# A change to a kernel

A Trainium2 kernel in raw Bass. Each change is traced through the code before it is run; then its result is given, and at the end why.

## The inputs

From the reference program:

~~~python
D_MODEL = 1024
BATCH = 1
SEQ = 512
DEPTH = 2
HEAD_DIM = 64
N_DIFF = 4
DIFF_V = 2 * HEAD_DIM
N_FOX = 8
N_SB = 8
N_BRANCH = 3
D_FF = 2816
Q_BLOCK = 128
EPS = 1e-6
SUBLN_EPS = 1e-5
A_QK = N_DIFF * 2 * HEAD_DIM
W_A = N_DIFF * DIFF_V
W_B = N_FOX * HEAD_DIM
W_C = N_SB * HEAD_DIM
IN_SIZES = (A_QK, A_QK, W_A, W_B, W_B, W_B, N_FOX, W_C, W_C, W_C, N_BRANCH * D_MODEL)
N_IN = 9 * 512 + N_FOX + N_BRANCH * D_MODEL
kernel_name = "hybrid_diff_fox_stickbreak_macaron"
_drawn_inputs = setup_inputs
def setup_inputs(seed: int = 0) -> dict:
    key = jax.random.key(seed)
    ks = jax.random.split(key, 24)
    f32 = jnp.float32
    def nrm(k, shape, fan_in):
        return jax.random.normal(k, shape, f32) * fan_in ** -0.5
    def gain(k, shape):
        return 1.0 + 0.05 * jax.random.normal(k, shape, f32)
    return {
        "x": jax.random.normal(ks[0], (BATCH, SEQ, D_MODEL), f32),
        "ffn1_norm": gain(ks[1], (DEPTH, D_MODEL)),
        "ffn1_w1": nrm(ks[2], (DEPTH, D_MODEL, D_FF), D_MODEL),
        "ffn1_w3": nrm(ks[3], (DEPTH, D_MODEL, D_FF), D_MODEL),
        "ffn1_w2": nrm(ks[4], (DEPTH, D_FF, D_MODEL), D_FF),
        "mix_norm": gain(ks[5], (DEPTH, D_MODEL)),
        "w_in": nrm(ks[6], (DEPTH, D_MODEL, N_IN), D_MODEL),
        "forget_bias": jax.random.uniform(ks[7], (DEPTH, N_FOX), f32, 1.0, 4.0),
        "diff_lq1": 0.1 * jax.random.normal(ks[8], (DEPTH, HEAD_DIM), f32),
        "diff_lk1": 0.1 * jax.random.normal(ks[9], (DEPTH, HEAD_DIM), f32),
        "diff_lq2": 0.1 * jax.random.normal(ks[10], (DEPTH, HEAD_DIM), f32),
        "diff_lk2": 0.1 * jax.random.normal(ks[11], (DEPTH, HEAD_DIM), f32),
        "diff_subln": gain(ks[12], (DEPTH, DIFF_V)),
        "proj_a": nrm(ks[13], (DEPTH, W_A, D_MODEL), W_A),
        "proj_b": nrm(ks[14], (DEPTH, W_B, D_MODEL), W_B),
        "proj_c": nrm(ks[15], (DEPTH, W_C, D_MODEL), W_C),
        "w_out": nrm(ks[16], (DEPTH, D_MODEL, D_MODEL), D_MODEL),
        "ffn2_norm": gain(ks[17], (DEPTH, D_MODEL)),
        "ffn2_w1": nrm(ks[18], (DEPTH, D_MODEL, D_FF), D_MODEL),
        "ffn2_w3": nrm(ks[19], (DEPTH, D_MODEL, D_FF), D_MODEL),
        "ffn2_w2": nrm(ks[20], (DEPTH, D_FF, D_MODEL), D_FF),
        "final_norm": gain(ks[21], (D_MODEL,)),
    }
def setup_inputs(seed=0):
    import zlib
    import numpy as np
    out = dict(_drawn_inputs(seed))
    spreads = {}
    factors = {'diff_lq1': 3.531, 'diff_lk2': 3.203}
    for name, (base, spread) in spreads.items():
        noise = np.random.default_rng([zlib.crc32(name.encode()), seed]).standard_normal(out[name].shape)
        drawn = base * np.exp(spread * noise) if base else spread * noise
        out[name] = __import__('jax').numpy.asarray(drawn.astype(out[name].dtype))
    for name, factor in factors.items():
        out[name] = (out[name] * factor).astype(out[name].dtype)
    return out
~~~

## The kernel

This version passes the check below. Parts that the changes do not touch are left out, as marked.

~~~python
from contextlib import ExitStack, contextmanager
import math
import numpy as np
import concourse.bass as bass
from concourse import mybir
F32 = mybir.dt.float32
F32R = mybir.dt.float32r
BF16 = mybir.dt.bfloat16
F16 = mybir.dt.float16
ACT = mybir.ActivationFunctionType
ALU = mybir.AluOpType
AX_X = mybir.AxisListType.X
P = 128
D_MODEL, SEQ, DEPTH, D_FF = 1024, 512, 2, 2816
HEAD = 64
N_DIFF, N_FOX, N_SB = 4, 8, 8
EPS, SUBLN_EPS = 1e-6, 1e-5
ND = D_MODEL // P
# ... lines 19 to 25 left out
UNIT = 8
SLOTS = 3
QK_TILES = 18
RAWS = SLOTS + 1
# ... lines 30 to 41 left out
PIECES = 7
# ... lines 43 to 49 left out
V_COLS = 3 * 2 * SEQ
GAINS = 3 * DEPTH + 1
P_GAIN = 0
P_SUBLN = P_GAIN + GAINS * ND
P_FB = P_SUBLN + DEPTH
P_WF = P_FB + DEPTH
P_END = P_WF + DEPTH * ND * N_FOX
C_IDENT, C_ONES, C_SEL = 0, P, 2 * P
# ... lines 58 to 64 stand in the diff
GROUPS = (LATE[:4], LATE[4:8])
PLAIN_DOWN = (0, 1, *range(2, NF - 2, 2), *LATE[8:-1], NF - 2, NF - 1)
# ... lines 67 to 70 left out
LANDINGS = tuple(1 + DEPTH * (2 * (UP_UNITS // RAWS + DOWN_UNITS // RAWS) + HEAD_UNITS * NT // SLOTS + TAIL_UNITS // SLOTS
# ... lines 72 to 81 left out
    def next(self, n=1):
        self.n += n
        return self.n
class Counts:
    def __init__(self, eng, sems):
        self.eng = eng
        self.reg, self.more, self.base = {}, {}, {}
        for s in sems:
            self.reg[s] = eng.alloc_register(f"count_{len(self.reg)}_{eng.engine}".replace(".", "_"))
            eng.reg_mov(self.reg[s], 0)
            self.more[s], self.base[s] = 0, 0
    def value(self, sem, ahead=0):
        if self.base[sem] is None:
            self.base[sem] = self.eng.snap(self.reg[sem])
        return self.base[sem] + (self.more[sem] + ahead)
    def skip(self, sem, n=1):
        self.more[sem] += n
    def next(self, sem, n=1):
        self.more[sem] += n
        return self.value(sem)
    def peek(self, sem, n=1):
        return self.value(sem, n)
    def fold(self):
        for s, n in self.more.items():
            if n:
                self.eng.reg_add(self.reg[s], self.reg[s], n)
            self.more[s] = 0
            self.base[s] = None
    def read(self):
        for s in self.reg:
            self.base[s] = None
    @contextmanager
    def turns(self, first, last):
        self.fold()
        with self.eng.Fori(first, last) as i:
            self.read()
            yield i
            self.fold()
        self.read()
def trunk(nc, x, stream, params, lambdas, const, const_r, const_b, out):
    ctx = ExitStack()
    with ctx:
        def sb(name, cols, dt=F32):
            return ctx.enter_context(nc.sbuf_tensor(name, [P, cols], dt))
# ... lines 126 to 130 left out
        QK = 2 * O_LO
        PT_HI = QK + QK_TILES * SEQ
        PT_LO = PT_HI + PT_SIZE
        AREA = PT_LO + PT_SIZE
# ... lines 135 to 140 left out
        w_hi = sb("w_hi", PIECES * SEQ, F32R)
        w_lo_whole, w_lo = sb_two("w_lo", PIECES * SEQ)
        rstd = sb("rstd", SEQ)
        area_whole, area = sb_two("area", AREA)
        v_area_whole, v_area = sb_two("v_area", V_COLS)
        o_rest = w_raw[:, SLOTS * UNIT * P:SLOTS * UNIT * P + SEQ]
        o_whole = w_raw[:, SLOTS * UNIT * P + SEQ:RAWS * UNIT * P]
        scratch, scratch_r = sb_two("scratch", 8 * SEQ)
        bias_l = w_lo_whole[:, (PIECES - 1) * SEQ:]
        base_l = sb("base_l", SEQ, F16)
# ... lines 151 to 156 stand in the diff
        stat = sb("stat", 24)
        ident, ones = (cst[:, c:c + P] for c in (C_IDENT, C_ONES))
        def g_hi(f):
            return area[:, f * 2 * SEQ:f * 2 * SEQ + SEQ]
        def g_lo(f):
            return area[:, f * 2 * SEQ + SEQ:(f + 1) * 2 * SEQ]
        def half(hd):
            return slice(hd * HEAD, (hd + 1) * HEAD)
# ... lines 165 to 172 left out
        def k_bias(branch, hd):
            return qk_tile(branch * 8 + 6 + hd)
        run_rounded = q_rest(0, 0)
# ... lines 176 to 180 left out
        def tile(k):
            return scratch[:, k * SEQ:(k + 1) * SEQ]
# ... lines 183 to 192 left out
        def token_sum(which, k, tail=False):
# ... lines 194 to 204 left out
        def whole(which, k, tail=False):
# ... lines 206 to 257 left out
        def piece_source(n, units, tail=False):
            if n == 2:
                return third_place(tail)
            which, part = ((0, 0), (1, 0), None, (0, 1), (0, 0), (0, 1), (1, 1))[n]
# ... lines 262 to 278 left out
            return tile((7, 2, 3)[k])
        def first_square(d):
# ... lines 281 to 286 stand in the diff
            return w[:, (k * UNIT + b) * P:(k * UNIT + b + 1) * P]
        def sem(name):
            return ctx.enter_context(nc.semaphore(name))
# ... lines 290 to 294 left out
        const_set = sem("const_set")
        zeros_set = sem("zeros_set")
        landed = [sem(f"landed{k}") for k in range(RAWS)]
        sum_set = sem("sum_set")
        snap_set = sem("snap_set")
        w_hi_set = sem("w_hi_set")
        w_set = sem("w_set")
        unit_done = sem("unit_done")
        vec_done = sem("vec_done")
        act_done = sem("act_done")
        pads_set = sem("pads_set")
# ... lines 306 to 311 stand in the diff
        rstd_set = sem("rstd_set")
        gate_in = sem("gate_in")
        gate_out = sem("gate_out")
        hid_set = sem("hid_set")
        g_hi_set = sem("g_hi_set")
        g_set = sem("g_set")
        g_part_set = sem("g_part_set")
        lam_in = sem("lam_in")
        lam_out = sem("lam_out")
# ... lines 321 to 326 stand in the diff
        qk_hi_set = sem("qk_hi_set")
        qk_set = sem("qk_set")
# ... lines 329 to 338 left out
        beta_set = sem("beta_set")
# ... lines 340 to 358 left out
        block = ctx.enter_context(nc.Block())
        @block.sync
        def _(sp):
# ... lines 362 to 456 left out
            for k in range(SLOTS):
                sp.wait_ge(landed[k], 16 * LANDINGS[k])
        @block.gpsimd
        def _(pool):
            pool.memset(area[:, 0:SEQ].bitcast(F32), 0.0).then_inc(warm_set, 1)
            pool.memset(masks[:, P:MASK_ZEROS + (NQ - 1) * P], 0.0).then_inc(zeros_set, 1)
            for layer in range(DEPTH):
                pool.wait_ge(forget_mm, layer + 1)
                pool.memset(q_rest(2, 0)[half(1), :].bitcast(F32), 0.0).then_inc(pads_set, 1)
                pool.wait_ge(pads_set, 4 * layer + 1)
                pool.memset(q_rest(2, 1)[half(0), :].bitcast(F32), 0.0).then_inc(pads_set, 1)
                for n, part in enumerate((PT_HI, PT_LO)):
                    pool.wait_ge(pads_set, 4 * layer + 2 + n)
                    zeros = area[:, part + PT_OFF[-1] - P:part + PT_OFF[-1]]
# ... lines 471 to 477 stand in the diff
                pe.matmul(dst, hi, x_hi, start=start, stop=False, **kw)
                pe.matmul(dst, hi, x_lo, start=False, stop=False, **kw)
                return pe.matmul(dst, lo, x_hi, start=False, stop=stop, **kw)
            def u(k):
                return u_hi[:, k * SEQ:(k + 1) * SEQ], u_lo[:, k * SEQ:(k + 1) * SEQ]
            def u_unit(bank, k, part=(0, UNIT), first=False):
                if part[0] == 0:
                    pe.wait_ge(w_set, c.next(w_set))
                for b in range(*part):
                    if first:
                        pe.wait_ge(u_set, c.next(u_set))
# ... lines 489 to 497 stand in the diff
                    at = (n if at_place is None else at_place) * SEQ + k * P
                    last = three(dst, w_hi[:, at:at + P], w_lo[:, at:at + P], *x(k), start=start and k == 0,
                                 stop=k == 3, skip_group_check=True)
                last.then_inc(unit_done, 1)
            def hidden_pair(s, first=False):
                pe.wait_ge(hid_set, c.next(hid_set, 2 if first else 1))
                pair(banks(s), first)
            def pair(of, first=False, tail=False):
                both, late, across = (half_bank(b) for b in of)
                product(0, both, lambda k: tokens(FIRST, k), True)
                if first:
                    pe.wait_ge(u_set, c.next(u_set, 4))
                product(1, across, lambda k: token_sum(ACROSS, k, tail), True)
                pe.wait_ge(snap_set, c.next(snap_set))
                if first:
                    pe.wait_ge(u_set, c.next(u_set, 4))
                product(2, both, lambda k: token_sum(TURNED, k, tail), False)
                product(3, late, lambda k: tokens(SECOND_LATE, k), True)
                pe.wait_ge(snap_set, c.next(snap_set, 2))
                if first:
                    pe.wait_ge(u_set, c.next(u_set, 8))
# ... lines 519 to 532 left out
            def down_pair(n):
                of = down_banks(n % 2)
                first, second = (ps[:, b, :] for b in of[:2])
# ... lines 536 to 539 left out
                else:
                    pe.wait_ge(h_set, c.peek(h_set, 0))
                    c.skip(h_set, 2)
                def pieces_set():
                    if n == 0:
                        pe.wait_ge(g_part_set, c.next(g_part_set, 4))
# ... lines 546 to 551 left out
                pe.wait_ge(snap_set, c.next(snap_set))
# ... lines 553 to 555 left out
                product(3, first[:, left], lambda k: hidden_half(1, k, 0), False, place(3))
                pe.wait_ge(snap_set, c.next(snap_set, 2))
                pieces_set()
                product(4, sums, lambda k: hidden_sum(SECOND, k), False, place(4))
                product(5, first[:, right], lambda k: hidden_half(1, k, 1), False, place(5))
                pieces_set()
# ... lines 562 to 573 stand in the diff
                    u_unit(2 * f + 1, (2 * f + 1) % SLOTS).then_inc(unit_done, 1)
                hidden_pair(0, first=True)
                with c.turns(0, (NF - PLAIN - 1) // 2) as _i:
                    hidden_pair(1)
                    hidden_pair(0)
                c.skip(hid_set, 2)
                pe.wait_ge(rstd_set, c.next(rstd_set))
                for n in range(ND // 2):
# ... lines 582 to 593 stand in the diff
                pe.wait_ge(rows_set, c.next(rows_set))
                if hd == 0:
# ... lines 596 to 598 left out
                for i in range(NQ):
                    n, m = max(WIDE, (i + 1) * P), slice(i * P, (i + 1) * P)
                    dst = ps[:, SB0 + i, 0:n]
# ... lines 602 to 642 left out
            def stick_scores(hd):
# ... lines 644 to 646 left out
                for i in range(NQ):
                    n, m = max(WIDE, (i + 1) * P), slice(i * P, (i + 1) * P)
                    dst = ps[:, SB0 + i, 0:n]
# ... lines 650 to 654 left out
            def unit(k, first_block=0, end=UNIT, first=False, before=True):
                if first_block == 0 and (k > 1 or k == 0 and before):
                    pe.wait_ge(staged, c.next(staged, 1 if k else 2))
                last = u_unit(k % 2, k % SLOTS, (first_block, end), first)
                if end == UNIT:
                    last.then_inc(unit_done, 1)
# ... lines 661 to 673 left out
            def heads(before):
                if before:
                    rest_of_tile(unit)
                    unit(2)
                    turn_probs(0)
                    unit(3, 0, 3)
                    weighted_whole()
                    unit(3, 3, 5)
# ... lines 682 to 696 stand in the diff
                unit(4, 3, 6)
                turn_values(0)
                turn_probs(0)
                unit(4, 6)
                unit(5, 0, 4)
                weighted(2, 0, before)
# ... lines 703 to 760 left out
            def tail():
# ... lines 762 to 782 left out
                for d in range(2):
                    pe.wait_ge(h_set, c.next(h_set))
                    pe.wait_ge(w_set, c.next(w_set))
                    out_blocks(d, range(UNIT - 1))
                for d in range(2):
                    out_blocks(d, (UNIT - 1,)).then_inc(unit_done, 1)
                for d in range(2, ND):
                    pe.wait_ge(h_set, c.next(h_set))
                    pe.wait_ge(w_set, c.next(w_set))
                    out_blocks(d, range(UNIT)).then_inc(unit_done, 1)
                c.skip(tail_read, 12 + 5 * (ND // 2 - 1))
# ... lines 794 to 810 stand in the diff
            return stat[:, 8 + 4 * buf + i:9 + 4 * buf + i]
        def inverse(buf, i):
# ... lines 813 to 819 stand in the diff
            return prob[buf][:, Q_OFF[i]:Q_OFF[i] + (i + 1) * P]
        def kept_after(i):
            return prob[1][:, Q_OFF[i] + 1:Q_OFF[i] + (i + 1) * P + (i > 0)]
        def half_tile(hd):
            return ps[:, AUX, :].rearrange("p (j e) -> p j e", j=NQ)[:, :, hd * HEAD:(hd + 1) * HEAD]
        def half_val(branch, hd, part):
            at = HEAD * (hd ^ part)
# ... lines 827 to 833 stand in the diff
                return act.activation(dst, src, ACT.Copy)
            def split(k, after=1, raw=None, blocks=UNIT):
                raw = k if raw is None else raw
                if after:
                    act.wait_ge(unit_done, c.next(unit_done, after))
                act.wait_ge(landed[raw], c.next(landed[raw], 16))
                hi(w_hi[:, k * UNIT * P:(k * UNIT + blocks) * P], w_raw[:, raw * UNIT * P:(raw * UNIT + blocks) * P]
                   ).then_inc(w_hi_set, 1)
            def u_part(at, gain):
                act.activation(u_hi[:, bass.ds(at, SEQ)], h[:, bass.ds(at, SEQ)], ACT.Copy, scale=times(gain)
                               ).then_inc(u_hi_set, 1)
            def follow(at, gain):
# ... lines 846 to 851 stand in the diff
                act.activation(rstd[:], ps[:, 7, :], ACT.Ln, bias=cst[:, C_EPS:C_EPS + 1],
                               scale=1.0 / D_MODEL).then_inc(act_done, 1)
                act.wait_ge(act_done, c.next(act_done))
                act.activation(rstd[:], rstd[:], ACT.Exp, scale=-0.5).then_inc(rstd_set, 1)
            def silu(t):
                act.wait_ge(gate_in, c.next(gate_in))
                act.activation(t, t, ACT.Silu).then_inc(gate_out, 1)
            def hidden_hi(at):
                act.wait_ge(hid_set, c.next(hid_set))
                hi(area[:, bass.ds(at, SEQ)], area_whole[:, bass.ds(at + SEQ, SEQ)]).then_inc(g_hi_set, 1)
            def scaled(k, gain, tail=False):
                act.activation(whole(SCALED, k, tail), h_half(k, 1), ACT.Copy, scale=times(gain)).then_inc(u_hi_set, 1)
            def across_hi(k, tail=False):
                act.wait_ge(sum_set, c.next(sum_set))
                hi(token_sum(ACROSS, k, tail)[0], whole(DIFF, k, tail)).then_inc(u_hi_set, 1)
            def turned_sum_hi(k, tail=False):
                act.wait_ge(sum_set, c.next(sum_set, 1 if k else 5))
                hi(token_sum(TURNED, k, tail)[0], whole(OWN, k, tail)).then_inc(u_hi_set, 1)
            def all_sum_hi(k, tail=False):
                act.wait_ge(sum_set, c.next(sum_set))
                hi(token_sum(ALL, k, tail)[0], whole(LAST, k, tail)).then_inc(u_hi_set, 1)
# ... lines 873 to 937 left out
            def down_hi(n, at, gain):
# ... lines 939 to 969 left out
                act.wait_ge(unit_done, c.next(unit_done, 2))
# ... lines 971 to 973 left out
                follow(at, gain)
# ... lines 975 to 986 stand in the diff
                across_hi(3)
# ... lines 988 to 1025 left out
                c.fold()
                for n in range(ND // 2):
# ... lines 1028 to 1054 stand in the diff
                    src = tile(k % 2)[half(hd), :]
                    if which == 0:
                        hi(q_twice(branch, hd)[half(1 - hd), :], src)
                        last = hi(q_twice(branch, hd)[half(hd), :], src)
                    else:
                        last = hi(k_both(branch, hd)[half(hd), :], src)
                        if branch != 2:
                            last = hi(k_bias(branch, hd)[half(hd), :], src)
                last.then_inc(qk_hi_set, 1)
# ... lines 1064 to 1069 left out
            def turned_hi(j):
                if j == 0:
                    act.wait_ge(probs_turned, c.next(probs_turned))
                hi(keys(PT_HI, j), ps[:, SB0 + j, 0:(NQ - j) * P]).then_inc(pt_hi_set, 1)
# ... lines 1074 to 1123 left out
            def heads(t, before):
                if before:
# ... lines 1126 to 1131 left out
                    qk_hi(2, 2, 1)
                    output_square()
                    split(2)
# ... lines 1135 to 1151 stand in the diff
                turned_hi(0)
                turned_hi(1)
# ... lines 1154 to 1156 left out
                qk_hi(1, 0, 3, 2)
# ... lines 1158 to 1332 left out
            act.wait_ge(landed[0], c.next(landed[0], 16))
            hi(w_hi[:, 0:SEQ], w_raw[:, 0:SEQ]).then_inc(w_hi_set, 1)
            u_part(SEQ, P_GAIN + 1)
            hi(w_hi[:, SEQ:2 * SEQ], w_raw[:, SEQ:2 * SEQ]).then_inc(w_hi_set, 1)
# ... lines 1337 to 1341 left out
            act.activation(acc, h[:, 0:SEQ], ACT.Square).then_inc(acc_set, 1)
            for d in range(1, ND):
                if d >= 5:
                    act.wait_ge(acc_set, d - 3)
                act.activation(first_square(d), h[:, d * SEQ:(d + 1) * SEQ], ACT.Square).then_inc(sq_set, 1)
                if d == 4:
                    split(2, after=0)
            act.wait_ge(small_landed, 16 * 2)
            act.wait_ge(zeros_set, 1)
# ... lines 1351 to 1366 stand in the diff
            scored = Steps()
            def lo(dst, src, hi_part):
                return dve.tensor_tensor(dst, src, hi_part.bitcast(F32), ALU.subtract)
            def split(k, raw=None, blocks=UNIT):
                dve.wait_ge(w_hi_set, c.next(w_hi_set))
                at = slice(k * UNIT * P, (k * UNIT + blocks) * P)
                raw = k if raw is None else raw
                lo(w_lo[:, at], w_raw[:, raw * UNIT * P:(raw * UNIT + blocks) * P], w_hi[:, at]).then_inc(w_set, 1)
                c.skip(w_set)
            def u_part(at, gain):
                dve.wait_ge(u_hi_set, c.next(u_hi_set))
                dve.scalar_tensor_tensor(u_lo[:, bass.ds(at, SEQ)], h[:, bass.ds(at, SEQ)], times(gain),
                                         u_hi[:, bass.ds(at, SEQ)].bitcast(F32), ALU.mult, ALU.subtract
                                         ).then_inc(u_set, 1)
            def add_square(square):
# ... lines 1382 to 1387 stand in the diff
                dve.wait_ge(h_set, c.next(h_set))
                add_square(SQ)
                u_part(at, gain)
            def halved(at, bank):
                dve.tensor_tensor(tile(4), ps[:, bank, :], rstd[:], ALU.mult).then_inc(vec_done, 1)
                dve.wait_ge(vec_done, c.next(vec_done))
                dve.scalar_tensor_tensor(h[:, bass.ds(at, SEQ)], tile(4), 0.5, h[:, bass.ds(at, SEQ)],
                                         ALU.mult, ALU.add).then_inc(h_set, 1)
            def square():
                dve.wait_ge(h_set, c.next(h_set))
                add_square(SQ)
            def plain_gate(f):
                dve.wait_ge(unit_done, c.next(unit_done))
                dve.tensor_tensor(plain_tile(f), ps[:, 2 * f, :], rstd[:], ALU.mult).then_inc(gate_in, 1)
            def plain_up(f):
                dve.wait_ge(unit_done, c.next(unit_done))
                dve.wait_ge(gate_out, c.next(gate_out))
                at = f * (2 * SEQ) + SEQ
                dve.tensor_tensor(area_whole[:, at:at + SEQ], plain_tile(f), ps[:, 2 * f + 1, :], ALU.mult
                                  ).then_inc(hid_set, 1)
# ... lines 1408 to 1524 left out
            def hidden_sum_lo(which, k):
                hi_part, lo_part = hidden_sum(which, k)
# ... lines 1527 to 1553 left out
            def hidden_parts(which):
                dve.wait_ge(sum_set, c.value(sum_set))
                for k in range(4):
                    if which == FIRST:
                        hi_half, lo_half = hidden_half(0, k, 0)
                        lo(lo_half, hidden_whole(0, k, 0), hi_half).then_inc(g_part_set, 1)
                    else:
                        f = GROUPS[1][k]
                        at = f * 2 * SEQ + SEQ
                        lo(g_lo(f), area_whole[:, at:at + SEQ], g_hi(f)).then_inc(g_part_set, 1)
            def add_products(s, right, at):
                values = (gate_tile(s), tile(2 * s + 1))[right]
                dve.wait_ge(snap_set, c.next(snap_set, 1 if right else 3))
                if right:
                    dve.tensor_tensor(up_half(s, 1), up_half(s, 1), up_half(s, 0), ALU.add).then_inc(vec_done, 1)
                else:
                    dve.tensor_tensor(gate_half(s, 1), gate_half(s, 1), up_half(s, 1), ALU.add).then_inc(vec_done, 1)
                dve.wait_ge(vec_done, c.next(vec_done))
                dve.tensor_tensor(values, values, rstd[:], ALU.mult).then_inc(vec_done, 1)
                dve.wait_ge(vec_done, c.next(vec_done))
# ... lines 1574 to 1580 stand in the diff
                    piece_lo(m, units, DOWN, place(m))
                if n:
# ... lines 1583 to 1616 left out
                dve.wait_ge(unit_done, c.next(unit_done, 3 + PIECES))
                halved(at, down_banks(s)[0])
                if last:
                    square()
                    last_products(n, at + SEQ)
# ... lines 1622 to 1629 stand in the diff
                    u_part(at, gain)
                    split(2, 2 - 2 * s)
# ... lines 1632 to 1638 stand in the diff
                across(2, own + 2)
                across(3, own + 3)
                second(0, own + 4)
# ... lines 1642 to 1647 stand in the diff
                turned_sum(3, own + 3)
                split(0, raw=3)
# ... lines 1650 to 1661 left out
                dve.wait_ge(rstd_set, c.next(rstd_set))
# ... lines 1663 to 1691 left out
                pair_vec(0, PLAIN * (2 * SEQ), first=True)
# ... lines 1693 to 1695 left out
                    pair_vec(0, at + 2 * SEQ)
                pair_vec(1, (NF - 2) * (2 * SEQ))
# ... lines 1698 to 1738 stand in the diff
            def take(k, scale):
                if k >= 2:
                    dve.wait_ge(qk_set, c.peek(qk_set, 0))
                dve.wait_ge(unit_done, c.next(unit_done))
                dve.scalar_tensor_tensor(tile(k % 2), ps[:, k % 2, :], scale, rstd[:], ALU.mult, ALU.mult
                                         ).then_inc(staged, 1)
# ... lines 1745 to 1747 left out
            def qk_lo(branch, which, k):
                dve.wait_ge(qk_hi_set, c.next(qk_hi_set))
                for hd in range(2):
                    src = tile(k % 2)[half(hd), :]
                    if which == 0:
                        last = lo(q_rest(branch, hd)[half(hd), :], src, q_twice(branch, hd)[half(hd), :])
                    else:
                        last = lo(k_both(branch, hd)[half(1 - hd), :], src, k_both(branch, hd)[half(hd), :])
                last.then_inc(qk_set, 1)
                c.skip(qk_set)
# ... lines 1758 to 1854 left out
            def heads(t, layer, before):
                if before:
                    rest_of_tile(t, layer, take)
                    turned_lo(0)
                    turned_lo(1)
# ... lines 1860 to 1868 stand in the diff
                stick_runs(2)
                stick_weights(1)
                stick_runs(3)
                stick_weights(2)
# ... lines 1873 to 1878 stand in the diff
                turned_lo(0)
# ... lines 1880 to 1882 left out
                take(4, 1.0)
# ... lines 1884 to 1944 left out
            def plain_mix(n, bank, d, before, done=None):
                m, part = tile(4), tile(5)
# ... lines 1947 to 2015 left out
            def products_vec(p, mixed):
                d, last = 2 * p, p == ND // 2 - 1
                units = tail_raws(p + 1, 0)
                first, second = turn_banks(5 * p - 2), turn_banks(5 * p - 1)
# ... lines 2020 to 2052 left out
            def pair_mix(bank, gates, done, n=0, mixes=None):
                m, part = tile(6), tile(7)
# ... lines 2055 to 2151 left out
            for layer in range(DEPTH):
# ... lines 2153 to 2155 left out
                dve.tensor_scalar(lam[:, layer:layer + 1], lam[:, layer:layer + 1], -lam_init(layer), None,
                                  ALU.add).then_inc(vec_done, 1)
                dve.wait_ge(vec_done, c.next(vec_done))
                dve.tensor_scalar(lam[:, 2 + layer:3 + layer], par[:, P_SUBLN + layer:P_SUBLN + layer + 1],
                                  1.0 - lam_init(layer), None, ALU.mult).then_inc(vec_done, 1)
# ... lines 2161 to 2163 left out
            dve.wait_ge(w_hi_set, c.next(w_hi_set))
            lo(w_lo[:, 0:SEQ], w_raw[:, 0:SEQ], w_hi[:, 0:SEQ]).then_inc(w_set, 1)
            c.skip(w_set)
            u_part(SEQ, P_GAIN + 1)
            dve.wait_ge(w_hi_set, c.next(w_hi_set))
            lo(w_lo[:, SEQ:2 * SEQ], w_raw[:, SEQ:2 * SEQ], w_hi[:, SEQ:2 * SEQ])
            for k in range(1, 4):
                dve.wait_ge(x_landed[k], 16 * 2 if k == 3 else 16)
                u_part(2 * k * SEQ, P_GAIN + 2 * k)
                u_part((2 * k + 1) * SEQ, P_GAIN + 2 * k + 1)
            split(1)
            dve.wait_ge(acc_set, c.next(acc_set))
            for d in range(1, ND):
                add_square(first_square(d))
# ... lines 2178 to 2184 stand in the diff
            for d in range(ND):
                g = P_GAIN + 3 * DEPTH * ND + d
                dve.scalar_tensor_tensor(tile(d), h[:, d * SEQ:(d + 1) * SEQ], par[:, g:g + 1], rstd[:],
                                         ALU.mult, ALU.mult).then_inc(y_set, 1)
def constants():
# ... lines 2190 to 2197 left out
    for head in range(N_DIFF):
        c[:, C_SEL + N_FOX + head] = ((row == ALIBI_L) | (row == ALIBI_R)) * 2.0 ** (-8.0 * (head + 1) / N_DIFF)
    for g, sign in enumerate((-1, -1, 1, 1)):
        c[:, C_MASK + g] = sign * (group == g)
    c[:, C_EPS], c[:, C_EPS + 1] = EPS, SUBLN_EPS
    r = np.zeros((P, ROUNDED * P), np.float32)
    def block(n):
# ... lines 2205 to 2210 stand in the diff
    left[(group == 2) | (group == 3)] = 1
    right[group < 2] = 1
# ... lines 2213 to 2215 left out
def weight_stream(a):
    empty = np.zeros((1, P, UNIT, P), np.float32)
    branch = {"a": 0, "b": 3 * 512, "c": 9 * 512 + N_FOX - 3 * 512}
    gate0 = 9 * 512 + N_FOX
    def columns(w, at, n=1):
        return w[:, at:at + n * P].reshape(ND, P, n, P).transpose(2, 1, 0, 3)
    def ffn(w1, w3, w2):
        both = np.stack([columns(w1, 0, NF), columns(w3, 0, NF)], 1).reshape(2 * NF, P, UNIT, P)
        blocks = w2.reshape(NF, P, ND, P).transpose(2, 1, 0, 3)
        plain, seven = blocks[:, :, list(PLAIN_DOWN)], blocks[:, :, [*GROUPS[0], *GROUPS[1]]]
        down = []
        for d in range(0, ND, 2):
            both_plain = np.concatenate([plain[d], plain[d + 1], np.zeros((P, UNIT - 4, P), np.float32)], 1)
            units = both_plain.reshape(P, 4, UNIT, P).transpose(1, 0, 2, 3)
            down += [units[:2], seven[d:d + 2], units[2:]]
        down = np.concatenate(down, 0)
        return [both, down]
# ... lines 2233 to 2285 left out
~~~

## The check

Each version is built for the chip and then run in the instruction-level simulator with its race detector on. The run must end, and the outputs must be finite and agree with the reference within bounds. A version can fail by a data race, a semaphore race, a deadlock, NaN or inf, wrong values, a read of memory that it has not written, or a refusal by the build. The simulator fills memory that was never written with NaN and refuses most reads of bytes that still belong to an earlier tile.

## Change 1, to the kernel above

~~~diff
--- before.py
+++ after.py
@@ -58,7 +58,7 @@
 C_MASK = C_SEL + N_FOX + N_DIFF
 C_EPS = C_MASK + 4
 C_END = C_EPS + 2
-R_CAUSAL, R_BEFORE, ROUNDED = 0, 1, 2
+R_CAUSAL, R_BEFORE, R_ONES, ROUNDED = 0, 1, 2, 3
 MASK_ZEROS = P + 2
 TAIL_ORDER = (1, 2, 0)
 LATE = tuple(range(PLAIN, NF, 2))
@@ -151,6 +151,7 @@
         base_r = sb("base_r", SEQ, F16)
         cst = sb("cst", C_END)
         masks = sb("masks", MASK_ZEROS + NQ * P, BF16)
+        ones_r = sb("ones_r", P, F32R)
         before_b, causal_w = masks[:, 0:NQ * P], masks[:, MASK_ZEROS:]
         par = sb("par", P_END)
         lam = sb("lam", 16)
@@ -281,6 +282,8 @@
             return (tile(4), tile(6), bias_l, rstd[:])[d % 4]
         prob = [scratch[:, 2 * SEQ:2 * SEQ + TRI], scratch[:, 2 * SEQ + TRI:2 * SEQ + 2 * TRI]]
         acc = tile(7)
+        acc_hi, acc_lo = (w[:, (PIECES - 1) * SEQ:PIECES * SEQ] for w in (w_hi, w_lo))
+        forget_rest, key_sums = (v_area_whole[:, k * SEQ:(k + 1) * SEQ] for k in range(2))
         ps = ctx.enter_context(nc.psum_tensor("ps", [P, 8, SEQ], F32))
         AUX, OB, SB0 = 2, 3, 4
         def slot(w, k, b=0):
@@ -306,6 +309,8 @@
         h_set = sem("h_set")
         sq_set = sem("sq_set")
         acc_set = sem("acc_set")
+        acc_hi_set = sem("acc_hi_set")
+        acc_lo_set = sem("acc_lo_set")
         u_hi_set = sem("u_hi_set")
         u_set = sem("u_set")
         ms_set = sem("ms_set")
@@ -321,6 +326,7 @@
         wf_hi_set = sem("wf_hi_set")
         wf_set = sem("wf_set")
         forget_mm = sem("forget_mm")
+        forget_turned = sem("forget_turned")
         forget_in = sem("forget_in")
         forget_out = sem("forget_out")
         staged = sem("staged")
@@ -471,7 +477,7 @@
                     pool.memset(zeros.bitcast(F32), 0.0).then_inc(pads_set, 1)
         @block.tensor
         def _(pe):
-            c = Counts(pe, [g_part_set, snap_set, w_set, u_set, acc_set, rstd_set, hid_set, g_set, h_set, wf_set, staged,
+            c = Counts(pe, [acc_lo_set, g_part_set, snap_set, w_set, u_set, acc_set, rstd_set, hid_set, g_set, h_set, wf_set, staged,
                             rows_set, qk_set, v_set, exp_set, prob_set, pt_set, o_sq, o_rstd, o_norm,
                             o_whole_set, o_set, tail_read, m_set, pads_set])
             def three(dst, hi, lo, x_hi, x_lo, start, stop, **kw):
@@ -489,9 +495,14 @@
                     last = three(ps[:, bank, :], slot(w_hi, k, b), slot(w_lo, k, b), *u(b),
                                  start=b == 0, stop=b == UNIT - 1)
                 return last
-            def sum_of_squares():
+            def whole_sum_of_squares():
                 pe.wait_ge(acc_set, c.next(acc_set, ND))
                 pe.matmul(ps[:, 7, :], ones, acc, start=True, stop=True).then_inc(ms_set, 1)
+            def sum_of_squares():
+                c.skip(acc_set, ND)
+                pe.wait_ge(acc_lo_set, c.next(acc_lo_set))
+                pe.matmul(ps[:, 7, :], ones_r[:], acc_hi, start=True, stop=False)
+                pe.matmul(ps[:, 7, :], ones_r[:], acc_lo, start=False, stop=True).then_inc(ms_set, 1)
             def product(n, dst, x, start, at_place=None):
                 pe.wait_ge(w_set, c.next(w_set))
                 for k in range(4):
@@ -562,12 +573,15 @@
                 product(6, second[:, left], lambda k: hidden_sum(LAST, k), False, place(6))
                 pe.wait_ge(snap_set, c.next(snap_set))
                 plain_down(LAST_SLOT, of, False)
-            def ffn(order):
+            def ffn(order, first=False):
                 c.skip(w_set, order.index(0))
                 u_unit(0, 0, first=True).then_inc(unit_done, 1)
                 c.skip(w_set, order.index(1) - order.index(0) - 1)
                 u_unit(1, 1).then_inc(unit_done, 1)
-                sum_of_squares()
+                if first:
+                    whole_sum_of_squares()
+                else:
+                    sum_of_squares()
                 c.skip(w_set, 1 - order.index(1))
                 for f in range(1, PLAIN):
                     u_unit(2 * f, 2 * f % SLOTS).then_inc(unit_done, 1)
@@ -582,12 +596,12 @@
                     down_pair(n)
                 c.skip(g_set, N_PLAIN)
             def forget():
-                pe.wait_ge(const_set, 1)
                 pe.wait_ge(wf_set, c.next(wf_set))
                 for k in range(ND):
                     at = PT_HI + k * P
-                    last = three(ps[:, AUX, :], area[:, at:at + P], area[:, at + ND * P:at + ND * P + P], *u(k),
-                                 start=k == 0, stop=k == ND - 1)
+                    u_k_hi, u_k_lo = u(k)
+                    pe.matmul(ps[:, AUX, :], area[:, at:at + P], u_k_hi, start=k == 0, stop=False)
+                    last = pe.matmul(ps[:, AUX, :], area[:, at:at + P], u_k_lo, start=False, stop=k == ND - 1)
                 last.then_inc(forget_mm, 1)
                 pe.wait_ge(rstd_set, c.next(rstd_set))
             def scores(branch, hd):
@@ -682,15 +696,15 @@
                     diff_norm()
                 else:
                     unit(0, first=True, before=False)
+                    pe.wait_ge(const_set, 1)
                     sum_of_squares()
-                    unit(1, 0, 2)
+                    unit(1, 0, 3)
                     forget()
-                    unit(1, 2)
+                    unit(1, 3)
                     unit(2)
-                    unit(3, 0, 5)
                     pe.wait_ge(pads_set, c.next(pads_set, 4))
                 stick_scores(0)
-                unit(3, 5)
+                unit(3, 5 if before else 0)
                 unit(4, 0, 3)
                 if before:
                     pe.wait_ge(o_rstd, c.next(o_rstd))
@@ -794,17 +808,17 @@
             pe.wait_ge(warm_set, 1)
             for _n in range(IDLE_PRODUCTS):
                 pe.matmul(ps[:, 7, :], area[:, 0:P], area[:, 0:SEQ], start=True, stop=True)
-            for _l in range(DEPTH):
-                ffn((0, 1, 2))
+            for layer in range(DEPTH):
+                ffn((0, 1, 2), layer == 0)
                 mixer()
                 ffn((2, 0, 1))
             for _n in range(LAST_PRODUCTS):
                 pe.matmul(ps[:, 0, :], area[:, 0:P], area[:, 0:SEQ], start=True, stop=True)
-            sum_of_squares()
+            whole_sum_of_squares()
         SQ = tile(5)
         def times(gain):
             return par[:, bass.ds(gain, 1)]
-        wf_bank = area[:, PT_HI:PT_HI + 2 * ND * P]
+        wf_bank = area[:, PT_HI:PT_HI + ND * P]
         def neg_max(buf, i):
             return stat[:, 4 * buf + i:4 * buf + i + 1]
         def total(buf, i):
@@ -813,7 +827,10 @@
             return stat[:, 16 + 4 * buf + i:17 + 4 * buf + i]
         def wf_source(layer, k):
             at = P_WF + layer * (ND * N_FOX) + k * N_FOX
-            return par[:, bass.ds(at, N_FOX)].unsqueeze(1).broadcast_to([P, P // N_FOX, N_FOX])
+            return par[:, bass.ds(at, N_FOX)].unsqueeze(1).broadcast_to([P, HEAD // N_FOX, N_FOX])
+        def wf_part(k, part):
+            at = k * P + part * HEAD
+            return wf_bank[:, at:at + HEAD].rearrange("p (r n) -> p r n", n=N_FOX)
         def keys(part, j):
             return area[:, part + PT_OFF[j]:part + PT_OFF[j] + (NQ - j) * P]
         def query_block(buf, i):
@@ -827,7 +844,7 @@
             return val(branch, hd).rearrange("p (j e) -> p j e", j=NQ)[:, :, at:at + HEAD]
         @block.scalar
         def _(act):
-            c = Counts(act, [sum_set, *landed, unit_done, act_done, h_set, ms_set, gate_in, hid_set, forget_in,
+            c = Counts(act, [acc_set, sum_set, *landed, unit_done, act_done, h_set, ms_set, gate_in, hid_set, forget_in,
                              staged, turned, score_set, max_set, probs_turned, o_mm, o_ms,
                              o_whole_set, o_norm, tail_read, m_mid])
             def hi(dst, src):
@@ -846,6 +863,9 @@
                 act.wait_ge(h_set, c.next(h_set))
                 act.activation(SQ, h[:, bass.ds(at, SEQ)], ACT.Square).then_inc(sq_set, 1)
                 u_part(at, gain)
+            def squares_hi():
+                act.wait_ge(acc_set, c.next(acc_set, ND))
+                hi(acc_hi, acc).then_inc(acc_hi_set, 1)
             def norm():
                 act.preload_act_table_set(LN_EXP)
                 act.wait_ge(ms_set, c.next(ms_set))
@@ -975,12 +995,16 @@
                 if last:
                     c.skip(unit_done)
                     follow(at + SEQ, gain + 1)
-            def ffn(gain):
+            def ffn(gain, first=False):
                 own = gain - ND
                 scaled(0, own)
                 scaled(1, own + 1)
                 scaled(2, own + 2)
                 scaled(3, own + 3)
+                if first:
+                    c.skip(acc_set, ND)
+                else:
+                    squares_hi()
                 across_hi(0)
                 across_hi(1)
                 across_hi(2)
@@ -1028,27 +1052,31 @@
                     down_hi(n, 2 * n * SEQ, gain + 2 * n)
                 c.fold()
             def forget(layer):
+                squares_hi()
                 for k in range(ND):
-                    dst = wf_bank[:, k * P:(k + 1) * P].rearrange("p (r n) -> p r n", n=N_FOX)
-                    last = hi(dst, wf_source(layer, k))
+                    last = hi(wf_part(k, 0), wf_source(layer, k))
                 last.then_inc(wf_hi_set, 1)
                 norm()
                 split(0)
                 qk_hi(2, 0, 0)
+                act.wait_ge(forget_mm, layer + 1)
+                for hd in range(2):
+                    last = act.activation(tile(4)[half(hd), :], ps[half(1 - hd), AUX, :], ACT.Copy)
+                last.then_inc(forget_turned, 1)
                 act.wait_ge(forget_in, c.next(forget_in))
                 act.activation(tile(2), tile(3), ACT.Abs).then_inc(act_done, 1)
                 act.wait_ge(act_done, c.next(act_done))
                 act.activation(tile(2), tile(2), ACT.Exp, scale=-1.0).then_inc(act_done, 1)
                 act.wait_ge(act_done, c.next(act_done))
                 act.activation(tile(2), tile(2), ACT.Ln, bias=1.0).then_inc(forget_out, 1)
+                qk_hi(2, 2, 1)
                 act.wait_ge(forget_in, c.next(forget_in))
                 hi(run_rounded, tile(4)).then_inc(forget_out, 1)
             def key_bias():
                 act.wait_ge(forget_in, c.next(forget_in))
                 for branch in (1, 0):
                     for hd in range(2):
-                        last = hi(k_bias(branch, hd)[half(1 - hd), :], tile(6)[half(1 - hd), :])
-                last.then_inc(act_done, 1)
+                        hi(k_bias(branch, hd)[half(1 - hd), :], key_sums[half(1 - hd), :])
             def qk_hi(branch, which, k, takes=1):
                 act.wait_ge(staged, c.next(staged, takes))
                 for hd in range(2):
@@ -1135,17 +1163,16 @@
                     output_rstd()
                 else:
                     split(1)
-                    qk_hi(2, 2, 1)
-                    key_bias()
-                    split(2)
                 act.preload_act_table(ACT.Sigmoid)
-                if not before:
-                    act.wait_ge(act_done, c.next(act_done))
                 stick_sigmoids(0)
                 stick_sigmoids(1)
                 stick_sigmoids(2)
                 stick_sigmoids(3)
+                if not before:
+                    split(2)
                 split(0)
+                if not before:
+                    key_bias()
                 values_hi(2)
                 if before:
                     output_hi(0, t - 1)
@@ -1351,16 +1378,17 @@
             hi(causal_w[:, (NQ - 1) * P:], scratch[:, R_CAUSAL * P:(R_CAUSAL + 1) * P])
             hi(before_b[:, 0:P], scratch[:, R_BEFORE * P:(R_BEFORE + 1) * P])
             hi(before_b[:, P:P + 1], ident[:, 0:1])
+            hi(ones_r[:], scratch[:, R_ONES * P:(R_ONES + 1) * P])
             hi(base_l[:], scratch[:, 1024:1024 + SEQ])
             hi(base_r[:], scratch[:, 1024 + SEQ:1024 + 2 * SEQ]).then_inc(const_set, 1)
             for layer in range(DEPTH):
-                ffn(layer * (3 * ND) + (P_GAIN + ND))
+                ffn(layer * (3 * ND) + (P_GAIN + ND), first=layer == 0)
                 mixer(layer, layer * (3 * ND) + (P_GAIN + 2 * ND))
                 ffn(layer * (3 * ND) + (P_GAIN + 3 * ND))
             norm()
         @block.vector
         def _(dve):
-            c = Counts(dve, [w_hi_set, w_set, sum_set, snap_set, unit_done, vec_done, h_set, sq_set, acc_set, u_hi_set,
+            c = Counts(dve, [acc_hi_set, w_hi_set, w_set, sum_set, snap_set, unit_done, vec_done, h_set, sq_set, acc_set, u_hi_set,
                              rstd_set, gate_out, g_hi_set, qk_hi_set,
                              v_hi_set, exp_set, keep_set, beta_set, run_set, pt_hi_set, o_rstd, o_norm, o_rest_set, o_hi_set,
                              proj_mm, tail_read, prob_set, qk_set])
@@ -1382,6 +1410,9 @@
                 dve.wait_ge(sq_set, c.next(sq_set))
                 dve.tensor_tensor(acc, acc, square, ALU.add).then_inc(acc_set, 1)
                 dve.wait_ge(acc_set, c.next(acc_set))
+            def squares_lo():
+                dve.wait_ge(acc_hi_set, c.next(acc_hi_set))
+                lo(acc_lo, acc, acc_hi).then_inc(acc_lo_set, 1)
             def update(at, bank, factor, gain):
                 dve.scalar_tensor_tensor(h[:, bass.ds(at, SEQ)], ps[:, bank, :], factor,
                                          h[:, bass.ds(at, SEQ)], ALU.mult, ALU.add).then_inc(h_set, 1)
@@ -1574,7 +1605,7 @@
                 dve.scalar_tensor_tensor(h[:, bass.ds(at, SEQ)], values, 0.5, h[:, bass.ds(at, SEQ)],
                                          ALU.mult, ALU.add).then_inc(vec_done, 1)
                 c.skip(vec_done)
-            def down_vec(n, at, gain):
+            def down_vec(n, at, gain, to_mixer):
                 s, last = n % 2, n == ND // 2 - 1
                 units = raws(1 - s)
                 def down_piece(m):
@@ -1622,8 +1653,11 @@
                     u_part(at, gain)
                     square()
                     u_part(at + SEQ, gain + 1)
+                    if to_mixer:
+                        squares_lo()
                     split(1)
-                    split(2)
+                    if not to_mixer:
+                        split(2)
                 else:
                     split(1, 3 - 2 * s)
                     square()
@@ -1632,7 +1666,7 @@
             def last_products(n, at):
                 dve.wait_ge(unit_done, c.next(unit_done))
                 halved(at, down_banks(n % 2)[1])
-            def ffn(gain):
+            def ffn(gain, first=False, to_mixer=False):
                 own = gain - ND
                 across(0, own)
                 across(1, own + 1)
@@ -1642,6 +1676,8 @@
                 second(1, own + 5)
                 second(2, own + 6)
                 second(3, own + 7)
+                if not first:
+                    squares_lo()
                 turned_sum(0, own)
                 turned_sum(1, own + 1)
                 turned_sum(2, own + 2)
@@ -1698,41 +1734,47 @@
                 last_pair_vec(0, (NF - 1) * (2 * SEQ))
                 with c.turns(0, 1) as i:
                     for n in range(ND // 2):
-                        down_vec(n, 2 * n * SEQ, gain + (i + 2 * n))
+                        down_vec(n, 2 * n * SEQ, gain + (i + 2 * n), to_mixer)
             def forget(layer):
                 dve.wait_ge(wf_hi_set, layer + 1)
                 for k in range(ND):
-                    dst, hi_part = (wf_bank[:, (n + k) * P:(n + k + 1) * P].rearrange("p (r n) -> p r n", n=N_FOX)
-                                    for n in (ND, 0))
-                    last = lo(dst, wf_source(layer, k), hi_part)
+                    last = lo(wf_part(k, 1), wf_source(layer, k), wf_part(k, 0))
                 last.then_inc(wf_set, 1)
+                split(2)
                 dve.wait_ge(rstd_set, c.next(rstd_set))
                 stage_qk(2, 0, 0)
                 y, soft, neg, run = tile(3), tile(2), tile(6), tile(4)
                 dve.wait_ge(forget_mm, layer + 1)
-                dve.tensor_tensor(y, ps[:, AUX, :], rstd[:], ALU.mult).then_inc(vec_done, 1)
+                dve.wait_ge(forget_turned, layer + 1)
+                dve.tensor_tensor(y, ps[:, AUX, :], run, ALU.add).then_inc(vec_done, 1)
+                dve.wait_ge(vec_done, c.next(vec_done))
+                dve.tensor_tensor(y, y, rstd[:], ALU.mult).then_inc(vec_done, 1)
                 dve.wait_ge(vec_done, c.next(vec_done))
                 dve.tensor_scalar(y, y, par[:, bass.ds(layer + P_FB, 1)], None, ALU.add).then_inc(forget_in, 1)
                 dve.wait_ge(forget_in, layer * 3 + 1)
                 dve.tensor_scalar(neg, y, -1.0, 0.0, ALU.mult, ALU.max).then_inc(vec_done, 1)
                 dve.wait_ge(vec_done, c.next(vec_done))
+                take(1, 1.0)
                 dve.wait_ge(forget_out, layer * 2 + 1)
                 dve.tensor_tensor_scan(run, soft, neg, 0.0, ALU.add, ALU.add).then_inc(forget_in, 1)
+                qk_lo(2, 2, 1)
                 dve.wait_ge(forget_in, layer * 3 + 2)
                 dve.wait_ge(forget_out, layer * 2 + 2)
+                lo(forget_rest, run, run_rounded).then_inc(vec_done, 1)
+                c.skip(vec_done)
+                split(1)
+            def mask(k):
+                return cst[:, C_MASK + k:C_MASK + k + 1]
+            def sums_of_forget():
                 run_hi = run_rounded.bitcast(F32)
-                lo(soft, run, run_rounded).then_inc(vec_done, 1)
+                dve.wait_ge(vec_done, c.value(vec_done))
+                dve.scalar_tensor_tensor(bias_l, run_hi, mask(0), base_l[:], ALU.mult, ALU.add).then_inc(vec_done, 1)
+                dve.scalar_tensor_tensor(key_sums, run_hi, mask(2), base_r[:], ALU.mult, ALU.add).then_inc(vec_done, 1)
                 dve.wait_ge(vec_done, c.next(vec_done))
-                def mask(k):
-                    return cst[:, C_MASK + k:C_MASK + k + 1]
-                dve.scalar_tensor_tensor(bias_l, run_hi, mask(0), base_l[:], ALU.mult, ALU.add).then_inc(vec_done, 1)
+                dve.scalar_tensor_tensor(bias_l, forget_rest, mask(1), bias_l, ALU.mult, ALU.add).then_inc(vec_done, 1)
                 dve.wait_ge(vec_done, c.next(vec_done))
-                dve.scalar_tensor_tensor(bias_l, soft, mask(1), bias_l, ALU.mult, ALU.add).then_inc(vec_done, 1)
+                dve.scalar_tensor_tensor(key_sums, forget_rest, mask(3), key_sums, ALU.mult, ALU.add).then_inc(forget_in, 1)
                 dve.wait_ge(vec_done, c.next(vec_done))
-                stage(1, 1.0)
-                dve.scalar_tensor_tensor(neg, run_hi, mask(2), base_r[:], ALU.mult, ALU.add).then_inc(vec_done, 1)
-                dve.wait_ge(vec_done, c.next(vec_done))
-                dve.scalar_tensor_tensor(neg, soft, mask(3), neg, ALU.mult, ALU.add).then_inc(forget_in, 1)
             def stage(k, scale):
                 take(k, scale)
                 split(k % SLOTS)
@@ -1860,9 +1902,10 @@
                     turned_lo(2)
                     turned_lo(3)
                     qk_lo(2, 0, 0)
-                qk_lo(2, 2, 1)
+                    qk_lo(2, 2, 1)
                 take(2, 1.0)
-                split(2)
+                if before:
+                    split(2)
                 stick_runs(0)
                 stick_runs(1)
                 stick_weights(0)
@@ -1873,6 +1916,9 @@
                 stick_weights(3)
                 if before:
                     output_lo(0, t - 1, layer)
+                else:
+                    sums_of_forget()
+                    split(2)
                 take(3, SCALE)
                 values_lo(2)
                 split(0)
@@ -2178,7 +2224,7 @@
                 if d == 4:
                     split(2)
             for layer in range(DEPTH):
-                ffn(layer * (3 * ND) + (P_GAIN + ND))
+                ffn(layer * (3 * ND) + (P_GAIN + ND), first=layer == 0, to_mixer=True)
                 mixer(layer, layer * (3 * ND) + (P_GAIN + 2 * ND))
                 ffn(layer * (3 * ND) + (P_GAIN + 3 * ND))
             dve.wait_ge(rstd_set, c.next(rstd_set))
@@ -2205,6 +2251,7 @@
         return r[:, n * P:(n + 1) * P]
     block(R_CAUSAL)[:] = np.where(q > k, NEG, 0)
     block(R_BEFORE)[:] = (q == k - 1)[:, ::-1]
+    block(R_ONES)[:] = 1
     pos = np.arange(SEQ)
     b = np.zeros((P, 2 * SEQ), np.float32)
     left, right = b[:, :SEQ], b[:, SEQ:]
~~~

### Trace

1. The hunks in order.
   - `ROUNDED` becomes 3. `ones_r` (128 F32R columns) is added.
   - `acc_hi`/`acc_lo` name piece 6 of `w_hi`/`w_lo`. `forget_rest`/`key_sums` name `v_area_whole` columns 0:512 and 512:1024.
   - New semaphores are `acc_hi_set`, `acc_lo_set` and `forget_turned`.
   - PE: the sum of squares becomes two F32R products, and the first and last norms keep `whole_sum_of_squares`. `forget` runs two products per k instead of three. `const_set` is awaited earlier. `unit(3)` moves behind `stick_scores(0)`.
   - `wf_bank` halves to 1024 columns, with the high part in columns 0:64 and the low part in 64:128 of each k.
   - ACT: `squares_hi` and the half swap into `tile(4)` are added. `qk_hi(2, 2, 1)` moves into `forget`. `key_bias` moves behind the sigmoids and loses its `act_done` increment and wait.
   - DVE: `squares_lo` is added and `split(2)` is deferred. `take(1)`, `qk_lo(2, 2, 1)` and `split(1)` are reordered in `forget`. The bias sums move to `sums_of_forget`.
   - Constants: `block(R_ONES)[:] = 1`.

2. Is `ones_r` written before it is read? ACT writes it from scratch columns 256:384, before the `base_r` copy that raises `const_set`. The base tables start at column 1024, so the wider constant does not reach them. The first F32R sum is in the mixer of layer 0, behind `pe.wait_ge(const_set, 1)`. Closed.

3. Do the new counts agree? ACT runs `squares_hi` in forget 0, ffn2 of layer 0, ffn1 of layer 1, forget 1 and ffn2 of layer 1, which is 5. DVE runs `squares_lo` at the end of down (`to_mixer`) twice and in the three ffns that are not first, which is 5. PE runs `sum_of_squares` 5 times. `acc_set` moves by ND per norm, with `c.skip(acc_set, ND)` where no wait is made. All three semaphores stand in their `Counts` lists, so the call inside `c.turns(0, 1)` has a register. Closed by the equal counts.

4. Does piece 6 collide with weights? `split(k)` covers 1024 columns for k = 0..2, ending at 3072, and piece 6 is 3072:3584. In the last down pair, the `unit_done` of `plain_down(LAST_SLOT, of, False)` leads to the last `h_set`, and the squares follow that. `bias_l` shares bytes with `acc_lo`, but DVE writes it only after `rstd_set`, which follows `ms_set` and therefore the PE read. The up-phase writer of piece 6 is not printed.

5. Is the folded forget product right? Rows 0:64 give the high weights times u and rows 64:128 the low weights times u. `HEAD // N_FOX` is 8, so row p belongs to head p % 8 in both halves. ACT copies each half into the other half of `tile(4)`, and DVE adds AUX to it, so every row holds the sum. DVE has one PSUM input and waits on `forget_turned`, so the two reads of bank AUX are ordered. Closed.

6. Do the splits still pair up? From forget on, ACT issues slots 0, 1, 2, 0. DVE issues the deferred 2 first, whose high part precedes these, and then 0 in `stage_qk` (body unprinted), 1, 2, 0. PE takes units in `w_set` order 0, 1, 2, 3. `unit(3)` needs `staged` from `take(1)`, which has no dependence on scores. No cycle appears.

7. Can ACT and DVE lock in `forget`? DVE issues `take(1, 1.0)` before waiting on the first `forget_out`. ACT raises that and then waits `staged` in `qk_hi(2, 2, 1)`, already supplied. ACT then waits for the second `forget_in` (the scan), issued before DVE's `qk_lo(2, 2, 1)`. Closed.

8. Are the sums sound? The first `bias_l` and `key_sums` writes raise `vec_done` to n+1 and n+2. The waits reach n+1 before the second `bias_l` op, n+2 before the second `key_sums` op and n+3 at the end. `key_bias` waits for the third `forget_in`, so its reads of `key_sums` follow. Closed.

9. What still protects the scratch tiles of `forget` from the sigmoids? `prob` covers scratch 1024:3584 if TRI is 10 blocks of 128, with prob[0] at 1024:2304 and prob[1] at 2304:3584. `y`, `soft` and `neg` are tiles 3, 2 and 6, all last read no later than the scan, which ACT awaits by the second `forget_in`. Those three are closed.

10. `run` is `tile(4)`, columns 2048:2560, straddling both prob buffers. After ACT raises the second `forget_out`, DVE issues `lo(forget_rest, run, run_rounded)`, which reads `tile(4)`. That increments only `vec_done`, awaited by DVE alone.

11. Does some chain lead from that read to `stick_sigmoids(0)`? Old ACT waited for the third `forget_in` in `key_bias` before the sigmoids, which followed every DVE read of `run`. That wait now comes after all four sigmoids and two splits. ACT's remaining printed gates are `split(1)`, on `unit_done` and `landed[1]`, and the score signal from PE.

12. Does PE supply the edge? Before `stick_scores(0)` it meets `wf_set`, `rstd_set`, `staged` of `take(0)`, `w_set` of slot 2 and `pads_set`. The scores need the branch 2 q and k, whose `qk_lo(2, 2, 1)` stands before the `forget_rest` read in DVE order. DVE's next signal to PE after that read is `w_set` of `split(1)`, awaited in `unit(4, 0, 3)`, after the scores. No printed edge remains. The Trainium skill's overview page says the engines run independently unless a semaphore orders them.

13. Do the sigmoids write there? Their bodies are left out. `kept_after` reads prob[1] as kept weights, and the removed `act_done` wait guarded ACT's read of `tile(6)`, in the tail of prob[1], ahead of the sigmoids. Filling prob[1] from 2304 covers 2304:2560 of `run`, and filling prob[0] covers 2048:2304. Either meets the DVE read. In time, ACT's split and table load probably make the sigmoid later, so values would survive, but that delay is not an order.

14. The remaining places: `run_rounded` sits in `q_rest(0, 0)`, which the branch 2 work does not touch. DVE's reads of `forget_rest` and `key_sums` are finished before ACT proceeds past `key_bias` to `values_hi(2)`. These close.

15. The forecast is a data race between DVE's read of `tile(4)` in `lo(forget_rest, ...)` and ACT's sigmoid write into `prob`, in layer 0. The doubt lies in the unprinted waits of `stick_scores` and `stick_sigmoids`. No other fault was found.

Verdict before the run: it fails with a data race (chance of passing: 32 in 100).

### Result

The version failed with a data race.

~~~text
RaceCondition: Single-core race (core 0)
WRITE(scratch_whole) without proper synchronization with prior op READ(scratch_whole) which is DVE instruction #587, but this WRITE is only synchronized with DVE instructions through #586.
Prior Instruction I-24997 : DVE TensorTensor wait:S[forget_out]>=2 out=[dt.float32@v_area_whole_set:[[3072, 128], [1, 512]]] in=[dt.float32@scratch_whole_set+2048:[[4096, 128], [1, 512]], dt.float32@area_set+14336:[[24320, 128], [1, 512]]] op=AluOpType.subtract  update:S[vec_done]++1
Current Instruction I-16766 : ACT Activation out=[dt.float32@scratch_whole_set+2176:[[4096, 128], [1, 128]]] in=[dt.float32@ps_set+2048:[[4096, 128], [1, 128]], 0, 1, 0] func=ActivationFunctionType.Sigmoid  update:S[beta_set]++1
~~~

## Trying a fix

Steps 10 to 13 found it. DVE #587, I-24997, is `lo(forget_rest, run, run_rounded)`, reading scratch 2048:2560. ACT's Sigmoid I-16766 writes 2176:2304, ordered only through #586. The moved `key_bias` removed that edge. The read must raise `forget_in`, awaited by ACT before `stick_sigmoids(0)`, leaving `key_bias` late.

~~~diff
--- before.py
+++ after.py
@@ -1165,4 +1165,6 @@
                     split(1)
                 act.preload_act_table(ACT.Sigmoid)
+                if not before:
+                    act.wait_ge(forget_in, c.next(forget_in))
                 stick_sigmoids(0)
                 stick_sigmoids(1)
@@ -1752,5 +1754,5 @@
                 dve.wait_ge(vec_done, c.next(vec_done))
                 dve.tensor_scalar(y, y, par[:, bass.ds(layer + P_FB, 1)], None, ALU.add).then_inc(forget_in, 1)
-                dve.wait_ge(forget_in, layer * 3 + 1)
+                dve.wait_ge(forget_in, layer * 4 + 1)
                 dve.tensor_scalar(neg, y, -1.0, 0.0, ALU.mult, ALU.max).then_inc(vec_done, 1)
                 dve.wait_ge(vec_done, c.next(vec_done))
@@ -1759,9 +1761,9 @@
                 dve.tensor_tensor_scan(run, soft, neg, 0.0, ALU.add, ALU.add).then_inc(forget_in, 1)
                 qk_lo(2, 2, 1)
-                dve.wait_ge(forget_in, layer * 3 + 2)
+                dve.wait_ge(forget_in, layer * 4 + 2)
                 dve.wait_ge(forget_out, layer * 2 + 2)
-                lo(forget_rest, run, run_rounded).then_inc(vec_done, 1)
-                c.skip(vec_done)
+                lo(forget_rest, run, run_rounded).then_inc(forget_in, 1)
                 split(1)
+                dve.wait_ge(forget_in, layer * 4 + 3)
             def mask(k):
                 return cst[:, C_MASK + k:C_MASK + k + 1]
~~~

ACT now waits for the third of four `forget_in` increments before any sigmoid, and `key_bias` takes the fourth. DVE waits for each increment before issuing the next, so no count is ambiguous. The third needs nothing that ACT issues after its new wait, so no cycle arises. The remaining risks are a left-out use of `forget_in` and a later race that the first one hid, perhaps around `bias_l` or `v_area`; passing is more likely than not. Chance of passing: 77 in 100.

The patched version passed the check.

The run confirms that the third `forget_in` orders the `tile(4)` read before the sigmoids; the patched version was not run on a chip. It cures the fault, giving up ACT's freedom to start the sigmoids before that read; DVE's own wait for the read moves from `sums_of_forget` to just after `split(1)`, and `key_bias` stays late. "DVE waits for each increment before issuing the next" is false for the fourth: no printed DVE wait counts it before layer 1's first. ACT counts it in `key_bias`. "The read must raise `forget_in`" is too strict: any semaphore that the read raises and ACT awaits before the sigmoids would give the edge.

## Why change 1 failed

A write needs a semaphore path from an earlier read of the same bytes on another engine. The race detector's message states the rule for this pair, and the Trainium skill's "The Big Picture" calls unsynchronised concurrent access to the same memory a real hazard. Before the change, `key_bias()` stood ahead of the sigmoids, and its wait for the third `forget_in` came after every read of `run`.

On a chip. Whether the accesses would overlap is not run: the scores and table load probably delay the sigmoid.

The trace in hindsight. Steps 10 to 13 decided it, with the right pair. Step 12's account, that the last printed edge to ACT ends before the `forget_rest` read, fits the message. Step 13 left open which buffer collides: the write lies inside the `prob[0]` range that it computed, in layer 0, since the read waits for `forget_out` at 2. The message also settles step 15's doubt about unprinted waits: none ordered this pair. Steps 9, 12 and 13 rested partly on left-out bodies and on `TRI` being ten blocks. Step 4 left an unprinted writer of piece 6, and the check of the patched version reports no race there.

To carry over. When a change moves a wait to a later place on its engine, list every access that the wait ordered before the instructions that now precede it. Each one that conflicts with such an instruction, such as a read of a scratch tile that the next stage overwrites, needs another path of order.
